# A change to a kernel

A Trainium2 kernel in raw Bass. Each change is traced through the code before it is run; then its result is given, and at the end why.

## The inputs

From the reference program:

~~~python
D_MODEL = 1024
BATCH = 1
SEQ = 512
DEPTH = 2
HEAD_DIM = 64
N_HEADS_MOBA = 8
N_HEADS_DIL = 8
N_HEADS_EVEN = N_HEADS_MOBA + N_HEADS_DIL
EVEN_WIDTH = N_HEADS_EVEN * HEAD_DIM
MOBA_BLOCK = 256
MOBA_TOPK = 3
MOBA_Q_CHUNK = 32
DIL_PAIRS = ((128, 1), (512, 4), (2048, 16))
N_HEADS_DIFF = 8
DIFF_HEAD_DIM = 64
DIFF_WIDTH = N_HEADS_DIFF * 2 * DIFF_HEAD_DIM
DIFF_Q_BLOCK = 128
DIFF_EPS = 1e-5
D_FF = 2816
CONV_WIDTH = 3
ROPE_THETA = 10000.0
NORM_EPS = 1e-6
N_EVEN = (DEPTH + 1) // 2
N_ODD = DEPTH // 2
f32 = jnp.float32
RET_HEADS = 4
RET_QK_DIM = 128
RET_V_DIM = 256
MLSTM_HEADS = 4
MLSTM_QK_DIM = 128
MLSTM_V_DIM = 256
CONV_WIDTH_2 = 4
CHUNK = 128
D_FF_2 = -(-8 * D_MODEL // (3 * 256)) * 256
ROPE_BASE = 10000.0
NORM_EPS_2 = 1e-5
DEEPNORM_ALPHA = (2 * DEPTH) ** 0.25
DEEPNORM_BETA = (8 * DEPTH) ** -0.25
RET_QK = RET_HEADS * RET_QK_DIM
RET_V = RET_HEADS * RET_V_DIM
ML_QK = MLSTM_HEADS * MLSTM_QK_DIM
ML_V = MLSTM_HEADS * MLSTM_V_DIM
def setup_inputs(seed=0):
    out = dict(first_inputs(seed))
    for name, value in second_inputs(seed + 1).items():
        if name != "x":
            out[name + "_2"] = value
    return out
def setup_inputs(seed=0):
    import zlib
    import numpy as np
    out = dict(_drawn_inputs(seed))
    spreads = {}
    factors = {'odd_lambda_q1': 3.726,
     'odd_lambda_k2': 8.0,
     'b_merge_2': 8.0,
     'conv_b_2': 8.0,
     'ret_norm_g_2': 36.179,
     'mlstm_norm_g_2': 34.876}
    for name, (base, spread) in spreads.items():
        noise = np.random.default_rng([zlib.crc32(name.encode()), seed]).standard_normal(out[name].shape)
        drawn = base * np.exp(spread * noise) if base else spread * noise
        out[name] = __import__('jax').numpy.asarray(drawn.astype(out[name].dtype))
    for name, factor in factors.items():
        out[name] = (out[name] * factor).astype(out[name].dtype)
    return out
~~~

## The kernel

This version passes the check below. Parts that the changes do not touch are left out, as marked.

~~~python
import math
from contextlib import ExitStack
import numpy as np
import concourse.bass as bass
from concourse import mybir
from concourse.alu_op_type import AluOpType as ALU
F32 = mybir.dt.float32
F32R = mybir.dt.float32r
BF16 = mybir.dt.bfloat16
ACT = mybir.ActivationFunctionType
AX_X = mybir.AxisListType.X
P = 128
S = 512
D = 1024
DT = D // P
TB = S // P
# ... lines 17 to 22 left out
DEPTH = 2
# ... lines 24 to 92 left out
            fm("w_gate_up_2", l, D, c, c + 256)
            fm("w_gate_up_2", l, D, D_FF + c, D_FF + c + 256)
        side_by_side(beside_norm)
        fm("w_down_2", l, D_FF, 0, D)
    return out
RAW, HL = 3, 4
SUMSQ, SUM, SPREAD, SPARE = 4, 5, 6, 7
ON_POOL = 6
# ... lines 101 to 106 stand in the diff
UNIT_AT = np.cumsum([0] + [u[3] * u[5] * P for u in UNITS]).tolist()
class Flows:
    def __init__(self, make):
        self.make, self.sems, self.count, self.at, self.final = make, {}, {}, {}, False
    def sem(self, flow):
        if flow not in self.sems:
            self.sems[flow] = self.make(flow)
# ... lines 114 to 116 left out
    def mark(self, flow, *keys, by=1):
        self.count[flow] = self.count.get(flow, 0) + by
        for key in keys:
            self.at[flow, key] = self.count[flow]
        return self.sem(flow), by
    def after(self, flow, key):
        value = self.at.get((flow, key), 0)
        assert value or not self.final, (flow, key)
        return self.sem(flow), value
class Counting:
    def matmul(self, *a, **k):
        return self
# ... lines 129 to 133 left out
        self.engine, self.passed = engine, {}
    def wait_ge(self, sem, value):
        if value > self.passed.get(sem.name, 0):
            self.passed[sem.name] = value
            self.engine.wait_ge(sem, value)
class Memory:
    def __init__(self, nc, banks):
        self.banks = banks
        self.bank = [banks[:, b * S:(b + 1) * S] for b in range(8)]
# ... lines 143 to 152 left out
        self.scr = [at(f"scratch{i}", [P, S], F32, big + 88 * K + 2 * K * i) for i in range(4)]
# ... lines 154 to 167 left out
        self.tally = small("diagonals", S)
# ... lines 169 to 171 left out
        for st in "ed":
# ... lines 173 to 217 left out
class Panels:
    def __init__(self, next_unit):
        self.next_unit, self.turn = next_unit, 0
    def fm(self, tiles, k_tiles, tile0=0, beside=None, within={}, hold_last=False):
        units = -(-k_tiles // 4)
        for panel in range(tiles // 2):
# ... lines 224 to 234 left out
    def tm_in_halves(self, beside, late=False):
        for group in range(4 * DT):
            panel, half, kt = group // (2 * DT), group // DT % 2, group % DT
# ... lines 238 to 246 left out
        for _ in beside:
            pass
    def tm(self, beside):
        for panel in range(2):
# ... lines 251 to 255 left out
        for _ in beside:
# ... lines 257 to 260 left out
        self.st, self.beside_product, self.pairs, self.turns = st, True, 0, 0
# ... lines 262 to 308 left out
def pe_program(e, fl, m):
    w = Once(e)
    mark, after, bank = fl.mark, fl.after, m.bank
    freed = [None] * 8
    at = {"unit": 0, "turn": 0}
    def bank_is_free(b):
        if freed[b]:
            w.wait_ge(*after(*freed[b]))
    def unit_is_split():
        u = at["unit"]
        at["unit"] += 1
        w.wait_ge(*after("w_hi", u))
# ... lines 321 to 345 stand in the diff
            f0 = tile0 + 2 * panel
            kt = 0
            while kt < k_tiles:
                u = unit_is_split()
                nk = UNITS[u][3]
                wh = m.w_hi[u % HL][:, 0:nk * 256].rearrange("p (k c) -> p k c", k=nk)
                wl = m.w_lo[u % HL][:, 0:nk * 256].rearrange("p (k c) -> p k c", k=nk)
                if split_end and panel == tiles // 2 - 1 and k_tiles - kt <= 6:
                    tile_by_tile(st, f0, banks, kt, k_tiles, hi, lo, u)
                    break
                for k in range(nk):
                    if (panel, kt) in ahead_of:
                        ahead_of[panel, kt]()
                    w.wait_ge(*after(ready[0], (ready[2], kt)))
                    w.wait_ge(*after(ready[1], (ready[2], kt)))
                    for step, (wt, a) in enumerate(((wh, hi), (wh, lo), (wl, hi))):
                        for j, b in enumerate(banks):
# ... lines 363 to 371 stand in the diff
                if in_third and panel == 2:
# ... lines 373 to 379 stand in the diff
        banks = []
        for _ in panels:
            banks.append([2 * (at["turn"] % 2), 2 * (at["turn"] % 2) + 1])
            at["turn"] += 1
        def products(p, u, k, kt, step):
            weight, a = ((m.w_hi, m.h_hi), (m.w_lo, m.h_hi), (m.w_hi, m.h_lo))[step]
            w.wait_ge(*after(ready[step // 2], (ready[2], kt)))
            for j, b in enumerate(banks[p]):
                if kt == 0 and step == 0:
                    bank_is_free(b)
                mm = e.matmul(bank[b][:, :], weight[u % HL][:, :].rearrange("p (k c) -> p k c", k=4)[:, k, j * P:(j + 1) * P],
                              a[:, kt, :], start=kt == 0 and step == 0, stop=kt == DT - 1 and step == 2)
            return mm
        units = [unit_is_split(), unit_is_split()]
        for k in range(4):
            for step in range(3):
                for p, u in enumerate(units):
                    mm = products(p, u, k, k, step)
                    if k == 3 and step == 2:
                        mm.then_inc(*mark("gemm", ("unit", u)))
        for p, (st, f0, evacuated) in enumerate(panels):
            u = unit_is_split()
            for k in range(4):
                for step in range(3):
                    mm = products(p, u, k, 4 + k, step)
            mm.then_inc(*mark("gemm", ("unit", u), ("tile", st, f0), ("tile", st, f0 + 1)))
            for j, b in enumerate(banks[p]):
                freed[b] = evacuated(f0 + j)
    def gemm_tm(st, hi, lo, ready, evacuated, beside):
        for panel in range(2):
            for kt0 in range(0, DT, 2):
# ... lines 411 to 413 left out
                for k in range(2):
# ... lines 415 to 417 left out
                    for pair in ((0, 1), (2, 3)):
                        for step, (a, wt) in enumerate(((hi, wh), (lo, wh), (hi, wl))):
                            for t in pair:
                                if kt == 0 and step == 0:
                                    bank_is_free(t)
                                mm = e.matmul(bank[t][:, :], a[:, kt, t * P:(t + 1) * P], wt[:, k, :],
                                              start=kt == 0 and step == 0, stop=kt == DT - 1 and step == 2)
                                if step == 2 and kt == DT - 1:
                                    keys = [("tm", st, panel, t)] + [("unit", u)] * (t == 3)
                                    mm.then_inc(*mark("gemm", *keys))
                                    freed[t] = evacuated(panel, t)
                if kt != DT - 1:
                    mm.then_inc(*mark("gemm", ("unit", u)))
                next(beside, None)
        for _ in beside:
            pass
    def gemm_tm_in_halves(st, hi, lo, ready, evacuated, beside):
        units = {}
        for group in range(4 * DT):
            panel, half, kt = group // (2 * DT), group // DT % 2, group % DT
            if half == 0 and kt % 2 == 0:
                units[kt // 2] = unit_is_split()
            u = units[kt // 2]
# ... lines 441 to 443 left out
            for step, (a, wt) in enumerate(((hi, wh), (lo, wh), (hi, wl))):
                for b in (0, 1):
                    t = 2 * half + b
                    if kt == 0 and step == 0:
                        bank_is_free(b)
                    mm = e.matmul(bank[b][:, :], a[:, kt, t * P:(t + 1) * P], wt, start=kt == 0 and step == 0,
                                  stop=kt == DT - 1 and step == 2)
                    if kt == DT - 1 and step == 2:
                        mm.then_inc(*mark("gemm", ("tm", st, panel, t), *[("unit", u)] * (t == 3)))
                        freed[b] = evacuated(panel, t)
            if half and kt % 2 and kt != DT - 1:
                mm.then_inc(*mark("gemm", ("unit", u)))
            for _ in range(STEPS_AFTER[group]):
                next(beside, None)
        for _ in beside:
            pass
    def keep_clock(n):
        w.wait_ge(*after("masks", 0))
# ... lines 462 to 476 stand in the diff
    def flush_tally(st):
        w.wait_ge(*after("sq_tally", (st, 7)))
        sum_square(m.tally, True, True, (st, 7))
        freed[SUMSQ] = ("root", st)
    def spread_columns(b, first):
        for tb in range(TB):
            mm = e.matmul(bank[b][:, tb * P:(tb + 1) * P], every_column(m.stats[:, first + tb:first + tb + 1]), m.ident[:, :],
                          start=tb == 0, stop=True, skip_group_check=True)
        return mm
    def spread_inverse(st):
        w.wait_ge(*after("r_col", st))
        bank_is_free(SPREAD)
        spread_columns(SPREAD, 208).then_inc(*mark("spread", st))
    def spread_for_products(st):
        spread_inverse(st)
        freed[SPREAD] = ("r_bc", st)
    def attention(st):
        q, k, v, prob, prob_t = m.q[st], m.k[st], m.v[st], m.prob[st], m.prob_t[st]
        results = 2 if st == "e" else 1
        banks = AttentionBanks(st)
        def scores(g, i):
            b = banks.scores()
            width = (i + 1) * P
            for c in range(2):
                bank_is_free(b[c])
# ... lines 502 to 530 left out
        def head_squares(n):
# ... lines 532 to 534 left out
            for tb in range(TB):
                mm = e.matmul(bank[b][:, tb:tb + 1], m.scr[4 + n % 2][:, tb * P:(tb + 1) * P], m.ones[:, 0:1],
                              start=tb == 0, stop=True, skip_group_check=True)
            mm.then_inc(*mark("headsq", n))
            freed[b] = ("head_sums", n)
        def finish_heads(f0, f1):
            yield
            for f in range(f0, f1):
                yield
                b = banks.turn()
                w.wait_ge(*after("head_inv", f0))
# ... lines 546 to 577 left out
        banks.beside_product = False
# ... lines 579 to 581 left out
    def ffn(tag, st, conv):
        ready = ("h_hi", "h_lo", st)
        for panel in range(FT // 2):
            first = conv and panel == 0
            if not conv and panel == 0:
                gemm_two_panels(ready, [("g" + tag, 0, lambda f: ("gate_act", (tag, f))), ("v" + tag, 0, lambda f: ("value_in", (tag, f)))])
                continue
            gemm_fm("g" + tag, 2, DT, m.h_hi, m.h_lo, ready, lambda f: ("gate_in" if conv else "gate_act", (tag, f)), 2 * panel,
                    beside=(lambda: flush_tally(st)) if first else None,
                    after_panel=(lambda: spread_for_products(st)) if first else None)
            gemm_fm("v" + tag, 2, DT, m.h_hi, m.h_lo, ready, lambda f: ("value_in", (tag, f)), 2 * panel)
        gemm_fm("dn" + tag, DT, FT, m.hid_hi[int(tag)], m.hid_lo[int(tag)], ("hid_hi", "hid_lo", tag), lambda f: ("x_new", ("dn" + tag, f)),
                in_third=None if conv else lambda: centre("r" + str(int(tag) - 1), "dn" + tag), split_end=tag != "0")
    def centre(st, gemm):
        w.wait_ge(*after("x_tally", (gemm, 3)))
        bank_is_free(SUM)
        e.matmul(bank[SUM][:, :], m.ones[:, :], m.tally[:, :], start=True, stop=True).then_inc(*mark("x_sum", st))
        freed[SUM] = ("centre", st)
    for layer, st in enumerate("ed"):
        rest = attention(st)
        gemm_fm(st + "o", DT, DT, m.o_hi[st], m.o_lo[st], ("o_hi", "o_lo", st), lambda f: ("x_new", (st + "o", f)), beside=rest)
        ffn(str(layer), f"f{layer}", True)
# ... lines 604 to 632 stand in the diff
            keep_clock(7)
        else:
            for b, row in ((0, 212), (1, 208)):
                bank_is_free(b)
                spread_columns(b, row).then_inc(*mark("row_again", (st, b)))
    for layer in range(DEPTH):
        L = str(layer)
        st = "r" + L
        ready = ("h_hi", "h_lo", st)
        def products(kind, h, score_banks, prepare_banks):
            if kind == "m":
                b = prepare_banks[h % 2]
                w.wait_ge(*after("row_max", L))
                w.wait_ge(*after("tables_in", "select" + L))
                bank_is_free(b)
                e.matmul(bank[b][:, :], m.select[:, h * P:(h + 1) * P], m.row[1][layer][0:NH2, :],
                         start=True, stop=True).then_inc(*mark("row_spread", (L, h)))
                freed[b] = ("gates", (L, h))
            yield
            if kind == "r":
                q_h, k_h = m.rq[layer][:, h, :], m.rk[layer][:, h, :]
                w.wait_ge(*after("roped", (L, h)))
                w.wait_ge(*after("roped", (L, NH2 + h)))
            else:
                q_h, k_h = m.mqk[layer][:, h, :], m.mqk[layer][:, NH2 + h, :]
                w.wait_ge(*after("mqk", (L, h)))
                w.wait_ge(*after("mqk", (L, NH2 + h)))
            for sb in range(TB):
                b, width = score_banks[sb % len(score_banks)], (TB - sb) * P
                bank_is_free(b)
                e.matmul(bank[b][:, 0:width], k_h[:, sb * P:(sb + 1) * P], q_h[:, sb * P:S],
                         start=True, stop=True).then_inc(*mark("scores", (kind + L, h, sb)))
                freed[b] = ("weighted", (kind + L, h, sb))
                if sb % 2:
                    yield
# ... lines 668 to 718 left out
        def gate_parts():
            bank_is_free(2)
            for kt in range(DT):
                rows = slice(kt % 4 * 32, kt % 4 * 32 + 32)
                w.wait_ge(*after("x_shifted" if layer else "x_normed", (st, kt)))
                g = e.matmul(bank[2][rows, :], m.p("w_if" + L, kt * 32, 32), m.x[:, kt, :], start=kt < 4, stop=kt >= 4,
                             skip_group_check=True)
# ... lines 726 to 742 left out
        for tb in range(TB):
            e.transpose(bank[6][:, tb * 4:tb * 4 + 4], m.row[2][layer][R, tb * P:(tb + 1) * P], m.ident[R, R])
        w.wait_ge(*after("row_floor", L))
        for tb in range(TB):
            t1 = e.transpose(bank[6][:, 16 + tb * 4:20 + tb * 4], m.row[0][layer][R, tb * P:(tb + 1) * P], m.ident[R, R])
        t1.then_inc(*mark("row_columns", L))
        freed[6] = ("floor", L)
# ... lines 750 to 769 left out
        for panel in range(DT // 2):
# ... lines 771 to 773 left out
        for panel in range(DT // 2):
# ... lines 775 to 782 left out
def act_program(e, fl, m, x_in):
    w = Once(e)
    mark, after, bank, scr, stats = fl.mark, fl.after, m.bank, m.scr, m.stats
    at = {"unit": 0, "split": 0}
    def split_unit():
        u = at["split"]
        if u < N_UNITS:
            n = UNITS[u][3] * UNITS[u][5]
            w.wait_ge(*after(f"raw_landed{u % RAW}", u))
            if u >= HL:
                w.wait_ge(*after("gemm", ("unit", u - HL)))
            e.activation(m.w_hi[u % HL][:, 0:n], m.raw[u % RAW][:, 0:n], ACT.Copy).then_inc(*mark("w_hi", u))
            at["split"] += 1
    def next_unit():
        while at["split"] < min(at["unit"] + HL, N_UNITS):
            split_unit()
        at["unit"] += 1
    walk = Panels(next_unit)
    def square(st, f):
        if f == 0:
            e.activation(m.tally[:, :], m.x[:, 0, :], ACT.Square).then_inc(*mark("squared", (st, 0)))
            return
        if f >= 3:
            w.wait_ge(*after("sq_tally", (st, f - 2)))
        e.activation(scr[4 + f % 2][:, :], m.x[:, f, :], ACT.Square).then_inc(*mark("squared", (st, f)))
    def root(st, eps, summed):
        w.wait_ge(*after("sumsq", summed))
        e.activation(stats[:, 208:212], bank[SUMSQ][:, 0:TB], ACT.Sqrt, bias=m.eps[:, eps:eps + 1],
                     scale=1.0 / D).then_inc(*mark("root", st))
    def copy_inverse(st):
        w.wait_ge(*after("spread", st))
        e.activation(m.r_bc[:, :], bank[SPREAD][:, :], ACT.Copy).then_inc(*mark("r_bc", st))
    def load_root_table():
        e.activation(stats[:, 248:249], m.ones[:, 0:1], ACT.Sqrt)
    def residual(gemm, st, k_tiles, gain, beside=None):
        for tiles in walk.fm(DT, k_tiles, beside=beside, hold_last=not gain):
            if not gain and tiles[0][0] == DT - 2:
                load_root_table()
            if gain:
                for f, _ in tiles:
# ... lines 823 to 828 stand in the diff
        prob, prob_t, v = m.prob[st], m.prob_t[st], m.v[st]
        results = 2 if st == "e" else 1
        def exp(g, i):
            width = (i + 1) * P
            for c in range(2):
                n = 2 * g + c
                p = prob[n % len(prob)][:, TRQ[i]:TRQ[i] + width]
# ... lines 836 to 838 left out
        def transpose(g, kb, c):
            b = banks.turn()
# ... lines 841 to 845 left out
        def values(g):
            b = banks.values(g)
# ... lines 848 to 855 left out
            e.activation(scr[4 + g % 2][:, :], m.q[st][:, g, :], ACT.Square).then_inc(*mark("o_sq", g))
        def finish_heads(f0, f1):
# ... lines 858 to 864 left out
        finishing, scored, banks = iter(()), None, AttentionBanks(st)
# ... lines 866 to 892 left out
        for _ in walk.fm(DT, DT):
# ... lines 894 to 898 left out
        for panel, (_, t) in walk.tm_in_halves(under_values(steps, do)):
# ... lines 900 to 902 left out
        banks.beside_product = False
# ... lines 904 to 907 left out
        for f, _ in tiles:
            w.wait_ge(*after(made, (tag, f)))
            e.activation(m.hid_hi[int(tag)][:, f, :], scr[2 + f % 2][:, :], ACT.Copy).then_inc(*mark("hid_hi", (tag, f)))
    def conv_ffn(tag, st):
# ... lines 912 to 923 left out
        for panel in range(FT // 2):
            first = panel == 0
# ... lines 926 to 936 left out
    def ffn(tag, beside):
        for panel in range(FT // 2):
            next(beside, None)
            for tiles in walk.fm(2, DT, 2 * panel):
                for f, b in tiles:
                    w.wait_ge(*after("gemm", ("tile", "g" + tag, f)))
# ... lines 943 to 947 left out
    def layer_norm(st, gemm, k_tiles, shift, split):
# ... lines 949 to 952 left out
        def centred_square(f, s):
            e.activation(scr[s][:, :], m.x[:, f, :], ACT.Square).then_inc(*mark("centred_sq", (st, f)))
        def squares_four_five():
            for f in (4, 5):
                w.wait_ge(*after("x_new", (gemm, f)))
                centred_square(f, f)
        for tiles in walk.fm(DT, k_tiles, within={2: centre, 3: squares_four_five}, hold_last=True):
            if tiles[0][0] == 4:
# ... lines 961 to 970 stand in the diff
        w.wait_ge(*after("var", st))
        e.activation(stats[:, 208:212], stats[:, 220:224], ACT.Sqrt, bias=m.eps[:, 1:2]).then_inc(*mark("root", st))
        next_unit()
        if split:
            for f in range(DT):
                w.wait_ge(*after("x_normed", (st, f)))
                e.activation(m.h_hi[:, f, :], m.x[:, f, :], ACT.Identity, bias=m.p(shift, f)).then_inc(*mark("h_hi", (st, f)))
# ... lines 978 to 1021 left out
        for tb in range(TB):
# ... lines 1023 to 1054 left out
        for panel in range(DT // 2):
            for tiles in walk.fm(2, DT, 2 * panel):
                for f, b in tiles:
                    w.wait_ge(*after("gemm", ("tile", ("rg" if kind == "r" else "mo") + L, f)))
# ... lines 1059 to 1067 left out
        for tiles in walk.fm(2, DT, 2 * panel):
            for f, b in tiles:
                w.wait_ge(*after("gemm", ("tile", ("ga" if kind == "r" else "gb") + L, f)))
# ... lines 1071 to 1090 left out
    for n, st in enumerate("ed"):
# ... lines 1092 to 1097 left out
    for f in range(DT):
        w.wait_ge(*after("x_normed", ("r0", f)))
        e.activation(m.h_hi[:, f, :], m.x[:, f, :], ACT.Copy).then_inc(*mark("h_hi", ("r0", f)))
# ... lines 1101 to 1103 left out
        for tiles in walk.fm(DT, DT):
            for f, b in tiles:
                w.wait_ge(*after("gemm", ("tile", "qk" + L, f)))
# ... lines 1107 to 1111 left out
        for _ in shifting:
            pass
        for panel in walk.tm(early_weights()):
# ... lines 1115 to 1126 left out
        z, _, a_row, _ = [t[layer] for t in m.row]
# ... lines 1128 to 1136 left out
        for tiles in walk.fm(DT, DT):
            for f, b in tiles:
                w.wait_ge(*after("gemm", ("tile", "mqk" + L, f)))
# ... lines 1140 to 1154 left out
        for panel in walk.tm(early_gates()):
# ... lines 1156 to 1163 left out
        for panel in range(DT // 2):
# ... lines 1165 to 1168 left out
        for panel in range(DT // 2):
# ... lines 1170 to 1177 left out
def dve_program(e, fl, m):
    w = Once(e)
    mark, after, bank, scr, stats = fl.mark, fl.after, m.bank, m.scr, m.stats
    at = {"unit": 0, "split": 0}
    swapped = []
    def split_unit():
        u = at["split"]
        if u < N_UNITS:
# ... lines 1186 to 1189 left out
            at["split"] += 1
    def next_unit():
        while at["split"] < min(at["unit"] + HL, N_UNITS):
            split_unit()
        at["unit"] += 1
    walk = Panels(next_unit)
    def inverse_root(st):
        r_col = stats[:, 208:212]
        w.wait_ge(*after("root", st))
        e.reciprocal(r_col, r_col).then_inc(*mark("r_col", st))
    def tally_square(st, f):
        w.wait_ge(*after("squared", (st, f)))
        if f > 1:
            w.wait_ge(*after("sq_tally", (st, f - 1)))
# ... lines 1204 to 1210 stand in the diff
                    tally_square(st, 6)
            if gain:
                for f, _ in tiles:
                    low_part(st, f, gain)
# ... lines 1215 to 1220 stand in the diff
            for f in range(4):
                w.wait_ge(*after("x_new", (gemm, f)))
                e.tensor_tensor(m.x[:, f, :], m.x[:, f, :], m.r_bc[:, :], ALU.add).then_inc(*mark("centred", (st, f)))
            for f in range(4, DT):
                e.scalar_tensor_tensor(m.x[:, f, :], m.x[:, f, :], ALPHA, m.r_bc[:, :],
                                       ALU.mult, ALU.add).then_inc(*mark("prepared", (st, f)))
        def add_x(f, first=False):
            w.wait_ge(*after("x_new", (gemm, f)))
            if first:
                if f == 5:
                    w.wait_ge(*after("x_sum", st))
            else:
                w.wait_ge(*after("x_tally", (gemm, f - 1)))
            e.tensor_tensor(m.tally[:, :], m.x[:, f - 1, :] if first else m.tally[:, :], m.x[:, f, :],
                            ALU.add).then_inc(*mark("x_tally", (gemm, f)))
        def add_square(f, s):
            w.wait_ge(*after("centred_sq", (st, f)))
            if f > 1:
                w.wait_ge(*after("sq_sum", (st, f - 1)))
            e.tensor_tensor(scr[0][:, :], scr[0][:, :], scr[s][:, :], ALU.add).then_inc(*mark("sq_sum", (st, f)))
# ... lines 1241 to 1248 stand in the diff
                                           ALU.mult, ALU.add).then_inc(*mark("x_new", (gemm, f)))
                else:
                    w.wait_ge(*after("prepared", (st, f)))
                    e.tensor_tensor(m.x[:, f, :], m.x[:, f, :], bank[b][:, :], ALU.add).then_inc(*mark("x_new", (gemm, f)))
                if f in (1, 5):
                    add_x(f, first=True)
                elif f > 1 and f != 4:
# ... lines 1256 to 1265 left out
    def add_swapped():
        for key, f, dst, sin in swapped:
# ... lines 1268 to 1271 left out
            e.tensor_tensor(dst, dst, sw[:, :], ALU.add).then_inc(*mark("roped", (key, f)))
# ... lines 1273 to 1275 left out
        for f, _ in tiles:
# ... lines 1277 to 1280 left out
    def attention(st):
        q, k, v, prob, prob_t = m.q[st], m.k[st], m.v[st], m.prob[st], m.prob_t[st]
        results = 2 if st == "e" else 1
        def rope(key, dst, scale, beside, first):
            for tiles in walk.fm(DT, DT, beside=beside):
                if first:
                    first()
                    first = None
                for f, b in tiles:
                    w.wait_ge(*after("gemm", ("tile", key, f)))
# ... lines 1291 to 1298 left out
        def scores(g, i):
            for c, b in enumerate(banks.scores()):
# ... lines 1301 to 1309 left out
                e.tensor_tensor_reduce(prob[n % len(prob)][:, TRQ[i]:TRQ[i] + width], bank[b][:, 0:width], m.mask_row(st, g, width),
                                       -1.0, 3e38, ALU.add, ALU.min, m.col(n, 0, i)).then_inc(*mark("neg_max", (st, n, i)))
# ... lines 1312 to 1326 left out
        def normalise(g, i):
# ... lines 1328 to 1333 left out
            else:
                e.scalar_tensor_tensor(p0, p1, m.col(n + 1, 2, i), p0, ALU.mult, ALU.add).then_inc(*mark("normed", (st, n, i)))
# ... lines 1336 to 1346 left out
        def head_squares(n):
# ... lines 1348 to 1350 left out
            e.scalar_tensor_tensor(stats[:, 128 + TB * n:128 + TB * (n + 1)], bank[b][:, 0:TB], 1.0 / P,
                                   stats[:, 160 + TB * n:160 + TB * (n + 1)], ALU.mult, ALU.add).then_inc(*mark("head_sums", n))
# ... lines 1353 to 1371 left out
        def lambdas():
# ... lines 1373 to 1377 left out
            e.tensor_reduce(stats[:, 200:202], scr[4][:, 0:2 * HD].rearrange("p (a b) -> p a b", a=2),
                            AX_X, ALU.add).then_inc(*mark("lam_sums", 0))
# ... lines 1380 to 1383 left out
            e.tensor_scalar(stats[:, 205:206], stats[:, 204:205], -LAMBDA_INIT, None, ALU.add).then_inc(*mark("lam", 0))
            e.tensor_scalar(stats[:, 206:207], m.p("subln"), 1.0 - LAMBDA_INIT, None, ALU.mult).then_inc(*mark("subln_gain", 0))
        finishing, banks = iter(()), AttentionBanks(st)
# ... lines 1387 to 1421 left out
        for panel, (t, _) in walk.tm_in_halves(beside_values(steps), late=True):
# ... lines 1423 to 1425 left out
        banks.beside_product = False
# ... lines 1427 to 1443 left out
            w.wait_ge(*after("gemm", ("tile", gemm + tag, f)))
# ... lines 1445 to 1451 left out
        for f, _ in tiles:
# ... lines 1453 to 1456 left out
        for panel in range(FT // 2):
# ... lines 1458 to 1470 left out
        for panel in range(FT // 2):
# ... lines 1472 to 1475 left out
                    w.wait_ge(*after("gemm", ("tile", "v" + tag, f)))
# ... lines 1477 to 1482 left out
                hidden_low(tag, tiles)
    def layer_norm(st, gain, shift, split):
        def recentre(f):
            e.tensor_tensor(m.x[:, f, :], m.x[:, f, :], bank[SUM][:, :], ALU.add).then_inc(*mark("recentred", (st, f)))
        w.wait_ge(*after("sumsq", (st, "squares")))
        w.wait_ge(*after("mean_sq", st))
        e.scalar_tensor_tensor(stats[:, 220:224], m.sums(SUMSQ), 1.0 / D, stats[:, 216:220],
# ... lines 1490 to 1496 stand in the diff
        for f in range(DT + 1 if split else ON_POOL):
            if f == 2:
                next_unit()
            if f < DT:
                w.wait_ge(*after("recentred", (st, f)))
                e.scalar_tensor_tensor(m.x[:, f, :], m.x[:, f, :], m.p(gain, f), bank[SPREAD][:, :],
                                       ALU.mult, ALU.mult).then_inc(*mark("x_normed", (st, f)))
            if f + ahead < (DT if split else ON_POOL):
                recentre(f + ahead)
            if f and split:
                g = f - 1
                w.wait_ge(*after("h_hi", (st, g)))
                e.scalar_tensor_tensor(m.h_lo[:, g, :], m.x[:, g, :], m.p(shift, g), f32(m.h_hi[:, g, :]),
                                       ALU.add, ALU.subtract).then_inc(*mark("h_lo", (st, g)))
# ... lines 1511 to 1517 left out
    def values_low(panel):
        for t in range(TB):
            columns = slice(panel * 512, (panel + 1) * 512)
# ... lines 1521 to 1523 left out
    def weights(h, blocks, score_banks):
        for sb in blocks:
# ... lines 1526 to 1552 left out
        for tb in blocks:
# ... lines 1554 to 1569 left out
    def products(h, score_banks, prepare_banks):
        w.wait_ge(*after("row_spread", (L, h)))
        if h:
            w.wait_ge(*after("gates", (L, h - 1)))
        e.tensor_tensor(m.r_bc[:, :], bank[prepare_banks[h % 2]][:, :], m.causal_t_bf, ALU.add).then_inc(*mark("gate_mask", (L, h)))
        yield
        for sb in range(TB):
            width = (TB - sb) * P
            w.wait_ge(*after("gates", (L, h)))
            w.wait_ge(*after("scores", ("m" + L, h, sb)))
            if h >= 2:
                w.wait_ge(*after("outputs", ("m" + L, h - 2, TB - 1)))
            e.scalar_tensor_tensor(m.sm_m[h % 2][layer][:, TRI[sb]:TRI[sb] + width], bank[score_banks[sb % 2]][:, 0:width], DK ** -0.5,
                                   m.gates_t[layer][:, TRI[sb]:TRI[sb] + width],
                                   ALU.mult, ALU.mult).then_inc(*mark("weighted", ("m" + L, h, sb)))
            if sb % 2:
                yield
# ... lines 1587 to 1606 left out
    def gate_rows():
# ... lines 1608 to 1617 left out
        e.tensor_tensor_scan(big_f, lf, z, 0.0, ALU.add, ALU.add).then_inc(*mark("row_sum", L))
# ... lines 1619 to 1627 left out
    def mqk_taps(tiles):
        for back in (1, 2, 3):
            for f, _ in tiles:
                t, u = scr[f % 2], scr[2 + f % 2]
                w.wait_ge(*after(f"mqk_tap{4 - back}", (L, f)))
                e.scalar_tensor_tensor(t[:, back:S], u[:, 0:S - back], m.p("mconv_w" + L, (3 - back) * DT + f), t[:, back:S],
                                       ALU.mult, ALU.add).then_inc(*mark(f"mqk_tap{3 - back}", (L, f)))
# ... lines 1635 to 1651 left out
        for panel in range(DT // 2):
# ... lines 1653 to 1657 left out
        for _ in walk.fm(2, DT, 2 * panel):
            pass
        for tiles in walk.fm(2, DT, 2 * panel):
            for f, b in tiles:
                w.wait_ge(*after("gemm", ("tile", "pr" + L, f)))
# ... lines 1663 to 1665 left out
    def merge_mlstm(panel):
        for _ in walk.fm(2, DT, 2 * panel):
            pass
        for tiles in walk.fm(2, DT, 2 * panel):
            for f, b in tiles:
                w.wait_ge(*after("gemm", ("tile", "pm" + L, f)))
# ... lines 1672 to 1676 left out
            for f, _ in tiles:
                t = scr[2 + f % 2]
                w.wait_ge(*after("merged_m", (L, f)))
                e.tensor_tensor(t[:, :], t[:, :], m.y_ret[layer][:, f, :], ALU.add).then_inc(*mark("mix_sum", (L, f)))
# ... lines 1681 to 1697 left out
    for n, st in enumerate("ed"):
# ... lines 1699 to 1703 left out
    w.wait_ge(*after("spread", "r0"))
    for f in range(DT + 1):
        if f == 2:
            next_unit()
        if f < DT:
            w.wait_ge(*after("x_new", ("dn1", f)))
            e.scalar_tensor_tensor(m.x[:, f, :], m.x[:, f, :], m.p("final_norm", f), bank[SPREAD][:, :],
                                   ALU.mult, ALU.mult).then_inc(*mark("x_normed", ("r0", f)))
        if f:
            g = f - 1
            w.wait_ge(*after("h_hi", ("r0", g)))
            e.tensor_tensor(m.h_lo[:, g, :], m.x[:, g, :], f32(m.h_hi[:, g, :]), ALU.subtract).then_inc(*mark("h_lo", ("r0", g)))
    for layer in range(DEPTH):
# ... lines 1717 to 1719 left out
        for tiles in walk.fm(DT, DT):
            times_cos(L, tiles, turned, rope, "rope_copy")
        for panel in walk.tm(begin_retention()):
# ... lines 1723 to 1726 left out
        for tiles in walk.fm(DT, DT):
# ... lines 1728 to 1732 left out
        for panel in walk.tm(begin()):
# ... lines 1734 to 1745 left out
        e.tensor_tensor(stats[:, 32:48], stats[:, 0:32].rearrange("p (c two) -> p c two", two=2)[:, :, 1], wide,
                        ALU.add).then_inc(*mark("m_var", L))
        normalise_heads("m")
        gated("r")
        for panel in range(DT // 2):
            merge_ret(panel)
        gated("m")
        for panel in range(DT // 2):
# ... lines 1754 to 1759 left out
def pool_program(e, fl, m, params, tables):
    w = Once(e)
    mark, after, scr = fl.mark, fl.after, m.scr
# ... lines 1763 to 1770 left out
    for n, st in enumerate("ed"):
        if n:
            w.wait_ge(*after("gemm", ("tile", "dn0", DT - 1)))
        e.dma_start(m.rope[st][:, :], table(tables, "rope64")).then_inc(*mark("tables_in", ("rope", st), by=16))
        rows = [table(tables, "mask_rows")[:, i * S:(i + 1) * S] for i in range(2)]
        w.wait_ge(*after("sumsq", (st, 7)))
# ... lines 1777 to 1779 left out
        else:
            e.dma_start(m.tally[:, :], rows[0]).then_inc(*mark("mask_rows_in", 2, by=16))
            for f0, f1 in HEAD_BATCHES.values():
                inv_head = m.stats[:, 128 + TB * f0:128 + TB * f1]
                w.wait_ge(*after("head_sums", f1 - 1))
                e.tensor_tensor(inv_head, inv_head, m.eps[:, 2:3].to_broadcast([P, TB * (f1 - f0)]), ALU.pow).then_inc(*mark("head_inv", f0))
    for layer in range(DEPTH):
        L = str(layer)
        w.wait_ge(*after("gemm", ("tile", f"dn{1 + layer}", DT - 1)))
# ... lines 1789 to 1793 left out
    last = f"r{DEPTH}"
    w.wait_ge(*after("row_copy", (last, 0)))
    for f in range(ON_POOL, DT):
        e.tensor_tensor(m.x[:, f, :], m.x[:, f, :], m.r_bc[:, :], ALU.add).then_inc(*mark("recentred_pool", (last, f)))
    w.wait_ge(*after("row_copy", (last, 1)))
    for f in range(ON_POOL, DT):
        w.wait_ge(*after("recentred_pool", (last, f)))
        e.tensor_tensor(m.x[:, f, :], m.x[:, f, :], scr[3][:, :], ALU.mult).then_inc(*mark("scaled_pool", (last, f)))
def sp_program(e, fl, m, weights, x_in, y_out):
    w = Once(e)
    mark, after, scr = fl.mark, fl.after, m.scr
# ... lines 1805 to 1821 left out
    def swap(key, copied, half, before):
        for tiles in walk.fm(DT, DT):
            for f, _ in tiles:
# ... lines 1825 to 1830 left out
                for p0 in range(0, P, half):
                    p1 = p0 ^ half
                    d = e.dma_start(scr[2 + i][p0:p0 + half, :], scr[i][p1:p1 + half, :])
                    last = [(key, f)] if p0 + half == P else []
                    d.then_inc(*mark(f"halves_swapped{i}", *last, by=16))
    def through(tiles, k_tiles):
        for _ in walk.fm(tiles, k_tiles):
            pass
    for _ in range(RAW):
# ... lines 1840 to 1842 left out
    for _ in range(RAW):
        load_unit()
    for st in "ed":
        swap(st + "q", "rope_t", HD // 2, None)
        swap(st + "k", "rope_t", HD // 2, st + "q")
        for _ in walk.tm(iter(())):
# ... lines 1849 to 1854 left out
        for _ in walk.tm(iter(())):
            pass
        through(DT, DT)
        for _ in walk.tm(iter(())):
            pass
        for _ in range(7):
# ... lines 1861 to 1869 left out
        m = Memory(nc, ctx.enter_context(nc.psum_tensor("banks", [P, 8 * S], F32)))
# ... lines 1871 to 1881 left out
        for engine in (on_pe, on_act, on_dve, on_pool, on_sp):
# ... lines 1883 to 1930 left out
    for name, layer, k0, nk, c, w in weight_units():
# ... lines 1932 to 1937 left out
    tiles = lambda v: v.reshape(-1, P).T
# ... lines 1939 to 1972 left out
~~~

## The check

Each version is built for the chip and then run in the instruction-level simulator with its race detector on. The run must end, and the outputs must be finite and agree with the reference within bounds. A version can fail by a data race, a semaphore race, a deadlock, NaN or inf, wrong values, a read of memory that it has not written, or a refusal by the build. The simulator fills memory that was never written with NaN and refuses most reads of bytes that still belong to an earlier tile.

## Change 1, to the kernel above

~~~diff
--- before.py
+++ after.py
@@ -101,6 +101,7 @@
 LAST_ORDER = (0, 1, 2, 3, 6, 4, 5, 7)
 WIDE = 64
 X_ON_SP = 5
+HALVES = (slice(0, S // 2), slice(S // 2, S))
 K = 1024
 UNITS = weight_units()
 N_UNITS = len(UNITS)
@@ -321,25 +322,31 @@
         w.wait_ge(*after("w_lo", u))
         return u
     def tile_by_tile(st, f0, banks, kt0, k_tiles, hi, lo, u):
-        units, kt = [], kt0
+        units, kt, half_banks = [], kt0, (2 - banks[0], 3 - banks[0])
         while kt < k_tiles:
             if units:
                 u = unit_is_split()
             units.append((u, kt, UNITS[u][3]))
             kt += UNITS[u][3]
-        for j, b in enumerate(banks):
+        def products(j, b, tokens):
             for u, kt, nk in units:
                 wh, wl = (t[u % HL][:, 0:nk * 256].rearrange("p (k c) -> p k c", k=nk) for t in (m.w_hi, m.w_lo))
                 for k in range(nk):
                     for step, (wt, a) in enumerate(((wh, hi), (wh, lo), (wl, hi))):
-                        mm = e.matmul(bank[b][:, :], wt[:, k, j * P:(j + 1) * P], a[:, kt + k, :],
-                                      start=False, stop=kt + k == k_tiles - 1 and step == 2)
-                if j:
-                    mm.then_inc(*mark("gemm", ("unit", u), *[("tile", st, f0 + 1)] * (kt + nk == k_tiles)))
-            if not j:
-                mm.then_inc(*mark("gemm", ("tile", st, f0)))
+                        mm = e.matmul(bank[b][:, tokens], wt[:, k, j * P:(j + 1) * P], a[:, kt + k, tokens],
+                                      start=bool(j) and kt + k == kt0 and step == 0, stop=kt + k == k_tiles - 1 and step == 2)
+            return mm
+        products(0, banks[0], slice(0, S)).then_inc(*mark("gemm", ("tile", st, f0)))
+        for i, b in enumerate(half_banks):
+            bank_is_free(b)
+            done = products(1, b, HALVES[i])
+            if not i:
+                done.then_inc(*mark("gemm", ("half", st, f0 + 1)))
+            freed[b] = ("x_new", (st, f0 + 1) if i else (st, f0 + 1, 0))
+        done.then_inc(*mark("gemm", ("tile", st, f0 + 1), *[("unit", u) for u, _, _ in units]))
     def gemm_fm(st, tiles, k_tiles, hi, lo, ready, evacuated, tile0=0, beside=None, after_panel=None,
                 in_third=None, split_end=False, first=0, ahead_of={}):
+        last_whole = next(kt for kt in range(3, k_tiles, 4) if k_tiles - 1 - kt <= 6) if split_end else None
         for panel in range(first, tiles // 2):
             banks = [2 * (at["turn"] % 2), 2 * (at["turn"] % 2) + 1]
             at["turn"] += 1
@@ -363,9 +370,11 @@
                             if kt == 0 and step == 0:
                                 bank_is_free(b)
                             mm = e.matmul(bank[b][:, :], wt[:, k, j * P:(j + 1) * P], a[:, kt, :],
-                                          start=kt == 0 and step == 0, stop=kt == k_tiles - 1 and step == 2)
+                                          start=kt == 0 and step == 0,
+                                          stop=step == 2 and (kt == k_tiles - 1 or j == 1 and panel == tiles // 2 - 1 and kt == last_whole))
                     kt += 1
-                mm.then_inc(*mark("gemm", ("unit", u), *[("tile", st, f0 + j) for j in range(2) if kt == k_tiles]))
+                mm.then_inc(*mark("gemm", ("unit", u), *[("tile", st, f0 + j) for j in range(2) if kt == k_tiles],
+                                  *[("part", st, f0 + 1)] * (panel == tiles // 2 - 1 and kt - 1 == last_whole)))
                 if beside:
                     beside()
                     beside = None
@@ -373,7 +382,7 @@
                     in_third()
                     in_third = None
             for j, b in enumerate(banks):
-                freed[b] = evacuated(f0 + j)
+                freed[b] = ("x_part", (st, f0 + 1)) if split_end and j and panel == tiles // 2 - 1 else evacuated(f0 + j)
             if after_panel and panel == 0:
                 after_panel()
     def gemm_two_panels(ready, panels):
@@ -462,15 +471,15 @@
         bank_is_free(SPARE)
         for _ in range(n):
             e.matmul(bank[SPARE][:, :], m.ident_bf, m.causal_t_bf, start=True, stop=True)
-    def sum_square(tile, first, last, *keys):
+    def sum_square(tile, first, last, *keys, blocks=range(TB)):
         w.wait_ge(*after("small_in", 2))
         bank_is_free(SUMSQ)
-        for tb in range(TB):
+        for tb in blocks:
             mm = e.matmul(bank[SUMSQ][:, tb:tb + 1], tile[:, tb * P:(tb + 1) * P], m.ones[:, 0:1],
                           start=first and tb == 0, stop=last, skip_group_check=True)
         mm.then_inc(*mark("sumsq", *keys))
-    def token_sums(b, tile):
-        for tb in range(TB):
+    def token_sums(b, tile, blocks):
+        for tb in blocks:
             mm = e.matmul(bank[b][:, tb * WIDE:(tb + 1) * WIDE], tile[:, tb * P:(tb + 1) * P], m.ones[:, 0:WIDE],
                           start=tb == 0, stop=True, skip_group_check=True)
         return mm
@@ -604,29 +613,32 @@
     w.wait_ge(*after("sq_tally", ("r0", 6)))
     bank_is_free(SUMSQ)
     sum_square(m.tally, True, False, ("r0", "tally"))
+    w.wait_ge(*after("squared", ("r0", 7, 0)))
+    sum_square(m.scr[5], False, True, ("r0", 7, 0), blocks=(0, 1))
+    w.wait_ge(*after("squared", ("r0", 7)))
+    sum_square(m.scr[5], False, True, ("r0", 7), blocks=(2, 3))
+    freed[SUMSQ] = ("root", "r0")
     keep_clock(2)
-    w.wait_ge(*after("squared", ("r0", 7)))
-    sum_square(m.scr[5], False, True, ("r0", 7))
-    freed[SUMSQ] = ("root", "r0")
-    keep_clock(3)
     spread_inverse("r0")
     freed[SPREAD] = ("x_normed", ("r0", DT - 1))
     keep_clock(6)
     def layer_norm(st, gemm, clock_after):
-        keep_clock(6)
+        w.wait_ge(*after("x_tally", (gemm, 7, 0)))
+        bank_is_free(SPREAD)
+        token_sums(SPREAD, m.tally, (0, 1))
+        w.wait_ge(*after("sq_sum", (st, 7, 0)))
+        bank_is_free(SUMSQ)
+        token_sums(SUMSQ, m.scr[0], (0, 1))
         w.wait_ge(*after("x_tally", (gemm, 7)))
-        bank_is_free(SPREAD)
-        token_sums(SPREAD, m.tally).then_inc(*mark("sumsq", (st, "sum")))
+        token_sums(SPREAD, m.tally, (2, 3)).then_inc(*mark("sumsq", (st, "sum")))
         w.wait_ge(*after("sq_sum", (st, 7)))
-        bank_is_free(SUMSQ)
-        token_sums(SUMSQ, m.scr[0]).then_inc(*mark("sumsq", (st, "squares")))
+        token_sums(SUMSQ, m.scr[0], (2, 3)).then_inc(*mark("sumsq", (st, "squares")))
         freed[SUMSQ] = ("var", st)
         freed[SPREAD] = ("mean_sq", st)
         w.wait_ge(*after("mean", st))
         bank_is_free(SUM)
         spread_columns(SUM, 212).then_inc(*mark("mean_row", st))
         freed[SUM] = ("recentred", (st, DT - 1 if clock_after else ON_POOL - 1))
-        keep_clock(1)
         spread_inverse(st)
         freed[SPREAD] = ("x_normed", (st, DT - 1 if clock_after else ON_POOL - 1))
         if clock_after:
@@ -823,6 +835,13 @@
                     w.wait_ge(*after("x_new", (gemm, f)))
                     e.activation(m.h_hi[:, f, :], m.x[:, f, :], ACT.Copy, scale=m.p(gain, f)).then_inc(*mark("h_hi", (st, f)))
             for f, _ in tiles:
+                if st == "r0" and f == DT - 1:
+                    w.wait_ge(*after("sq_tally", (st, f - 2)))
+                    for i, half in enumerate(HALVES):
+                        w.wait_ge(*after("x_new", (gemm, f) if i else (gemm, f, 0)))
+                        e.activation(scr[5][:, half], m.x[:, f, half], ACT.Square).then_inc(
+                            *mark("squared", (st, f) if i else (st, f, 0)))
+                    continue
                 w.wait_ge(*after("x_new", (gemm, f)))
                 square(st, f)
     def attention(st):
@@ -961,10 +980,14 @@
                 for f in range(4):
                     w.wait_ge(*after("centred", (st, f)))
                     centred_square(f, f)
-        for f in (6, 7):
-            w.wait_ge(*after("x_new", (gemm, f)))
-            w.wait_ge(*after("sq_sum", (st, f - 5)))
-            centred_square(f, f - 5)
+        w.wait_ge(*after("x_new", (gemm, 6)))
+        w.wait_ge(*after("sq_sum", (st, 1)))
+        centred_square(6, 1)
+        w.wait_ge(*after("sq_sum", (st, 2)))
+        for i, half in enumerate(HALVES):
+            w.wait_ge(*after("x_new", (gemm, 7) if i else (gemm, 7, 0)))
+            e.activation(scr[2][:, half], m.x[:, 7, half], ACT.Square).then_inc(
+                *mark("centred_sq", (st, 7) if i else (st, 7, 0)))
         w.wait_ge(*after("sumsq", (st, "sum")))
         e.activation(stats[:, 212:216], m.sums(SPREAD), ACT.Copy, scale=-1.0 / D).then_inc(*mark("mean", st))
         e.activation(stats[:, 216:220], m.sums(SPREAD), ACT.Square, scale=1.0 / D).then_inc(*mark("mean_sq", st))
@@ -1204,7 +1227,16 @@
         e.tensor_tensor(m.tally[:, :], m.tally[:, :], scr[4 + f % 2][:, :], ALU.add).then_inc(*mark("sq_tally", (st, f)))
     def residual(gemm, st, k_tiles, gain=None, beside=None):
         for tiles in walk.fm(DT, k_tiles, beside=beside, hold_last=st == "r0"):
+            if st == "r0" and tiles[1][0] == DT - 1:
+                last_part(gemm, tiles[1][1])
             for f, b in tiles:
+                if st == "r0" and f == DT - 1:
+                    w.wait_ge(*after("x_part", (gemm, f)))
+                    for i, half in enumerate(HALVES):
+                        w.wait_ge(*after("gemm", ("tile" if i else "half", gemm, f)))
+                        e.tensor_tensor(m.x[:, f, half], m.x[:, f, half], bank[(b ^ 2) - 1 + i][:, half], ALU.add).then_inc(
+                            *mark("x_new", (gemm, f) if i else (gemm, f, 0)))
+                    continue
                 w.wait_ge(*after("gemm", ("tile", gemm, f)))
                 e.tensor_tensor(m.x[:, f, :], m.x[:, f, :], bank[b][:, :], ALU.add).then_inc(*mark("x_new", (gemm, f)))
                 if st == "r0" and f == 6:
@@ -1215,6 +1247,10 @@
             for f, _ in tiles:
                 if f and (st != "r0" or f < 6):
                     tally_square(st, f)
+    def last_part(gemm, b):
+        f = DT - 1
+        w.wait_ge(*after("gemm", ("part", gemm, f)))
+        e.tensor_tensor(m.x[:, f, :], m.x[:, f, :], bank[b][:, :], ALU.add).then_inc(*mark("x_part", (gemm, f)))
     def centred_residual(gemm, st, k_tiles):
         def centre():
             w.wait_ge(*after("centre", st))
@@ -1241,8 +1277,29 @@
         def squares_four_five():
             add_square(4, 4)
             add_square(5, 5)
+        def halves_of_last(b):
+            f = DT - 1
+            for i, half in enumerate(HALVES):
+                w.wait_ge(*after("gemm", ("tile" if i else "half", gemm, f)))
+                w.wait_ge(*after("x_part", (gemm, f)))
+                e.tensor_tensor(m.x[:, f, half], m.x[:, f, half], bank[(b ^ 2) - 1 + i][:, half], ALU.add).then_inc(
+                    *mark("x_new", (gemm, f) if i else (gemm, f, 0)))
+                w.wait_ge(*after("x_tally", (gemm, f - 1)))
+                w.wait_ge(*after("x_new", (gemm, f) if i else (gemm, f, 0)))
+                e.tensor_tensor(m.tally[:, half], m.tally[:, half], m.x[:, f, half], ALU.add).then_inc(
+                    *mark("x_tally", (gemm, f) if i else (gemm, f, 0)))
+                w.wait_ge(*after("centred_sq", (st, f) if i else (st, f, 0)))
+                w.wait_ge(*after("sq_sum", (st, f - 1)))
+                e.tensor_tensor(scr[0][:, half], scr[0][:, half], scr[2][:, half], ALU.add).then_inc(
+                    *mark("sq_sum", (st, f) if i else (st, f, 0)))
         for tiles in walk.fm(DT, k_tiles, within={2: centre, 3: squares_four_five}, hold_last=True):
+            if tiles[1][0] == DT - 1:
+                w.wait_ge(*after("prepared", (st, DT - 1)))
+                last_part(gemm, tiles[1][1])
             for f, b in tiles:
+                if f == DT - 1:
+                    halves_of_last(b)
+                    continue
                 w.wait_ge(*after("gemm", ("tile", gemm, f)))
                 if f < 4:
                     e.scalar_tensor_tensor(m.x[:, f, :], m.x[:, f, :], ALPHA, bank[b][:, :],
@@ -1490,7 +1547,7 @@
                                ALU.mult, ALU.subtract).then_inc(*mark("var", st))
         inverse_root(st)
         w.wait_ge(*after("mean_row", st))
-        ahead = 2 if split else 3
+        ahead = 1 if split else 3
         for f in range(ahead):
             recentre(f)
         w.wait_ge(*after("spread", st))
~~~

### Trace

1. Hunks in order.
 - `HALVES`: two 256-column slices.
 - `tile_by_tile`: the last column tile goes to two `half_banks`, one per token half, with new keys "half" and both "unit" keys at the end.
 - `gemm_fm`: `last_whole`, an earlier stop, a "part" key, and `freed` set to "x_part".
 - `sum_square` and `token_sums`: a `blocks` argument.
 - PE r0 tail and `layer_norm`: split sums, `keep_clock` calls removed.
 - ACT `residual` and `layer_norm`: the square of tile 7 in halves (scr[5], scr[2]).
 - DVE `residual`, `last_part`, `halves_of_last`: x[7], tally and scr[0] in halves.
 - DVE `layer_norm`: `ahead` 2 becomes 1.

2. Shapes of the split. D_FF is 2816, and D_FF_2 = 11*256 = 2816, so in the down products k_tiles is 22 in units of 4,4,4,4,4,2. `tile_by_tile` starts at the first unit boundary with 22 - kt <= 6, so kt0 = 16. `last_whole` is the first of 3,7,11,15 with 21 - kt <= 6, so 15. At the end of that unit kt is 16 and `kt - 1 == last_whole` holds, so the "part" key rides on the matmul with j = 1, step 2, k tile 15. That is the last write to banks[1], whose stop is set there. With `split_end` false, `last_whole` is None and no comparison matches.

3. Do PE and DVE name the same half banks? For banks (0,1), `(2 - banks[0], 3 - banks[0])` is (2,3), and DVE with b = 1 computes `(b ^ 2) - 1 + i` = 2, 3. For banks (2,3), PE has (0,1) and DVE with b = 3 has 0, 1. They agree.

4. Accumulation. `products(0, ...)` keeps start False on banks[0], which in the down products holds k tiles 0..15. In each half bank start is set once, at kt0 (16 there), step 0. The Trainium skill (PSUM) says this clears the whole bank's bits; no other group is open there. Half bank 0 gets columns 0:256 and DVE reads `bank[...][:, half]` with the same slice; half bank 1 gets 256:512. No unwritten column is read. In the down products the sum is k 0..15 from `last_part` plus 16..21 from the halves.

5. Are the half banks free? Panel 2 (tiles 4,5) used that pair, leaving `freed` as x_new 4 and x_new 5. `bank_is_free(b)` waits for each just before its first matmul. Could this new wait form a cycle? DVE evacuates tiles 4 and 5 in panel 2's body, before it walks panel 3. Those adds need gemm tiles 4 and 5 and "prepared", and the x_sum on which "prepared" rests is issued by PE in panel 2. Nothing there needs panel 3's last units. No cycle.

6. Unit release is later: both units are freed only with the final matmul. If a splitter reaches the split that reuses a slot of these units before its last-panel work, it waits for PE. PE needs only x_new 4 and 5 and units already split; it does not need x_part to finish. The wait ends. The `hold_last` lines are left out, but either placement closes this way.

7. Bank collisions. While DVE reads banks[1] in `last_part`, PE writes banks[0], then the half banks. While DVE reads banks[0] for tile 6, PE is in the half banks. "half" permits reading half bank 0 while PE is in half bank 1. All are distinct banks.
 The next users wait on x_new 6 for banks[0], x_part for banks[1], x_new (7,0) and x_new 7 for the halves. The PE names `("x_part", (st, f0 + 1))` use the gemm name, as does DVE's mark. The banks match.

8. DVE r0, last panel. `last_part` waits "part", adds, and marks x_part. Tile 6 follows, with `tally_square(st, 6)` visible before f = 7. ACT reaches square 6 after x_new 6 and sq_tally 4, both available. For f = 7, DVE waits x_part, then "half" and "tile", so the same-engine read-after-write on x[7] is covered. The skill warns that order alone does not make that safe; here a semaphore does. `continue` skips nothing needed, since tile 7 was not tallied in r0 before.

9. ACT r0, f = 7: scr[5] held square 5, and `after("sq_tally", (st, f - 2))` is sq_tally 5, its reader. Each half waits its own x_new. PE waits sq_tally 6, sums tally with start on block 0, then adds scr[5] blocks 0,1 after squared (7,0) and blocks 2,3 after squared 7. `start=first and tb == 0` is False for both, so they accumulate on the columns of the first pass. Keys `("r0", 7)` remain for the root, and `freed[SUMSQ]` is set after all four blocks.

10. Centred path, last panel. `prepared` 7 is waited before `last_part`, so x[7] holds ALPHA*x plus the centre row. In `halves_of_last`, i = 0 waits "half", x_part, then x_tally 6, x_new (7,0), then centred_sq (7,0) and sq_sum 6. ACT's half waits x_new (7,0), and scr[2] was released by sq_sum 2. DVE issues x_new (7,0) before waiting for ACT, so no circle. i = 1 repeats this on the other 256 columns.

11. Where is sq_sum 6 made? The lines after `elif f > 1 and f != 4:` are left out. If `add_square(6, 1)` stands in the per-tile body, tile 6 reaches it before f = 7, and the new `continue` drops only tile 7's copy. If it stood after the tile loop, the wait would come first and tile 7 would be added twice. The diff leaves those lines alone while supplying tile 7's square itself, which the per-tile form explains, but no printed line settles it. This stays a residual risk.

12. PE `layer_norm`. x_tally (7,0) admits reads of tally columns 0:256; sq_sum (7,0) admits scr[0] columns 0:256. DVE's second-half writes touch 256:512, so the ranges are disjoint. In `token_sums`, start is on tb 0 only; blocks 2,3 write other 64-column strips with bits clear and overwrite. Matmuls complete in program order per the skill's TensorE page, so the mark on the second call covers the first. ACT reads SPREAD after "sum" while PE writes SUMSQ, a different bank.

13. Removed `keep_clock` calls. They took waits on masks and SPARE only. The data matmuls that follow have their own waits: x_tally, sq_sum, mean, r_col. Nothing relied on the dropped ones.

14. `ahead` = 1: recentre(0) comes first, then each trip f normalises f and recentres f + 1, up to 7 at f = 6. At f = 7, `8 < 8` is false. Every f waits its "recentred" key. recentre(7) overwrites x[7] only after mean_row, which follows x_tally 7; ACT's second read of x[7] ended before centred_sq 7, which DVE waited. No race.

15. Legality: the DVE adds take one PSUM input and one SBUF input, fp32. The PE operands are column slices of the same buffers. One new semaphore, x_part, is added.

16. No fault was found in the printed lines. The riskiest new access is the PE write into the half banks, closed by `bank_is_free(b)` on x_new 4 and 5. The remaining doubt is the unprinted place of tile 6's square; a misplacement there would first show as a hang. The forecast is a pass.

Verdict before the run: it passes the check (chance of passing: 82 in 100).

### Result

The version passed the check. It also gave the right result on a Trainium2 chip.

## Why change 1 passed

A near version failed with a data race:

~~~text
PsumBankConflict: PSUM bank conflict (core 0): DVE READ(banks) and the earlier PE WRITE(banks) both use PSUM bank 3, partitions 0-31, and nothing orders them: the earlier instruction is PE instruction #5282 and engine DVE is only synchronized with PE instructions through #5264.
Prior Instruction I-16917 :  PE Matmult out=[dt.float32@banks_set+1792:[[4096, 128], [1, 256]]] in=[dt.float32r@hid_hi_1_107_set+11008:[[11264, 128], [1, 256]], dt.float32r@w_lo3_62_set+384:[[1024, 128], [1, 128]]] start_tensor_calc=False stop_tensor_calc=True tile_size=(128, 128) tile_position=(0, 0)  update:S[gemm]++1
[cut]
~~~

From that version to this one (the hunks that bear on the fault; 3 others are left out):

~~~diff
--- before.py
+++ after.py
@@ -323,5 +323,5 @@
         return u
     def tile_by_tile(st, f0, banks, kt0, k_tiles, hi, lo, u):
-        units, kt = [], kt0
+        units, kt, half_banks = [], kt0, (2 - banks[0], 3 - banks[0])
         while kt < k_tiles:
             if units:
@@ -329,15 +329,20 @@
             units.append((u, kt, UNITS[u][3]))
             kt += UNITS[u][3]
-        def products(j, tokens):
+        def products(j, b, tokens):
             for u, kt, nk in units:
                 wh, wl = (t[u % HL][:, 0:nk * 256].rearrange("p (k c) -> p k c", k=nk) for t in (m.w_hi, m.w_lo))
                 for k in range(nk):
                     for step, (wt, a) in enumerate(((wh, hi), (wh, lo), (wl, hi))):
-                        mm = e.matmul(bank[banks[j]][:, tokens], wt[:, k, j * P:(j + 1) * P], a[:, kt + k, tokens],
-                                      start=False, stop=bool(j) or kt + k == k_tiles - 1 and step == 2, skip_group_check=bool(j))
+                        mm = e.matmul(bank[b][:, tokens], wt[:, k, j * P:(j + 1) * P], a[:, kt + k, tokens],
+                                      start=bool(j) and kt + k == kt0 and step == 0, stop=kt + k == k_tiles - 1 and step == 2)
             return mm
-        products(0, slice(0, S)).then_inc(*mark("gemm", ("tile", st, f0)))
-        products(1, HALVES[0]).then_inc(*mark("gemm", ("half", st, f0 + 1)))
-        products(1, HALVES[1]).then_inc(*mark("gemm", ("tile", st, f0 + 1), *[("unit", u) for u, _, _ in units]))
+        products(0, banks[0], slice(0, S)).then_inc(*mark("gemm", ("tile", st, f0)))
+        for i, b in enumerate(half_banks):
+            bank_is_free(b)
+            done = products(1, b, HALVES[i])
+            if not i:
+                done.then_inc(*mark("gemm", ("half", st, f0 + 1)))
+            freed[b] = ("x_new", (st, f0 + 1) if i else (st, f0 + 1, 0))
+        done.then_inc(*mark("gemm", ("tile", st, f0 + 1), *[("unit", u) for u, _, _ in units]))
     def gemm_fm(st, tiles, k_tiles, hi, lo, ready, evacuated, tile0=0, beside=None, after_panel=None,
                 in_third=None, split_end=False, first=0, ahead_of={}):
@@ -369,5 +374,6 @@
                                           stop=step == 2 and (kt == k_tiles - 1 or j == 1 and panel == tiles // 2 - 1 and kt == last_whole))
                     kt += 1
-                mm.then_inc(*mark("gemm", ("unit", u), *[("tile", st, f0 + j) for j in range(2) if kt == k_tiles]))
+                mm.then_inc(*mark("gemm", ("unit", u), *[("tile", st, f0 + j) for j in range(2) if kt == k_tiles],
+                                  *[("part", st, f0 + 1)] * (panel == tiles // 2 - 1 and kt - 1 == last_whole)))
                 if beside:
                     beside()
@@ -1222,9 +1228,12 @@
     def residual(gemm, st, k_tiles, gain=None, beside=None):
         for tiles in walk.fm(DT, k_tiles, beside=beside, hold_last=st == "r0"):
+            if st == "r0" and tiles[1][0] == DT - 1:
+                last_part(gemm, tiles[1][1])
             for f, b in tiles:
                 if st == "r0" and f == DT - 1:
+                    w.wait_ge(*after("x_part", (gemm, f)))
                     for i, half in enumerate(HALVES):
                         w.wait_ge(*after("gemm", ("tile" if i else "half", gemm, f)))
-                        e.tensor_tensor(m.x[:, f, half], m.x[:, f, half], bank[b][:, half], ALU.add).then_inc(
+                        e.tensor_tensor(m.x[:, f, half], m.x[:, f, half], bank[(b ^ 2) - 1 + i][:, half], ALU.add).then_inc(
                             *mark("x_new", (gemm, f) if i else (gemm, f, 0)))
                     continue
@@ -1239,4 +1248,8 @@
                 if f and (st != "r0" or f < 6):
                     tally_square(st, f)
+    def last_part(gemm, b):
+        f = DT - 1
+        w.wait_ge(*after("gemm", ("part", gemm, f)))
+        e.tensor_tensor(m.x[:, f, :], m.x[:, f, :], bank[b][:, :], ALU.add).then_inc(*mark("x_part", (gemm, f)))
     def centred_residual(gemm, st, k_tiles):
         def centre():
~~~

The easiest place to break was the overlap of DVE's add of token half 0 with PE's products for half 1. `half_banks` is `(2 - banks[0], 3 - banks[0])`, so each half gets its own bank, and `bank[(b ^ 2) - 1 + i]` reads the same one. The "half" increment thus admits a read of a bank PE has finished.

In the near version both halves went to `bank[banks[j]]` and DVE read `bank[b][:, half]`. The message's PE write is at banks offset 1792 = 3*512 + 256, the second half of bank 3, with `hid_hi_1` at 11008 = 21*512 + 256, the last k tile. DVE was synchronized through #5264. #5282 is 18 matmuls later, 6 k tiles times 3 steps, so #5264 is likely the "half" matmul. The DVE read is likely the first-half add in `residual`, since `hid_hi_1` belongs to dn1.

Disjoint columns do not help. The message and the Trainium skill (PSUM) state the rule by bank and partition quadrant, not by address.

In the down products, those for k tiles 0 to 15 stay in `banks[1]`. `last_part` takes them after "part", whose matmul is the last write there in this panel.

The trace in hindsight. The forecast was right. Step 7 decided it: "half" permits the read because PE is by then in the other half bank, matched by step 3's bank sums.

Step 15 is false in "The DVE adds take one PSUM input and one SBUF input": the tally and `scr[0]` adds in `halves_of_last` take two SBUF inputs, all over full 128 partitions from the same start.

Step 11 rested on left-out lines for tile 6's square; the pass settles that no hang or wrong value arises there. Step 2's unit sizes and step 6's `hold_last` also rested on left-out lines.

To carry over. When a matmul output is split so that a vector engine reads one part while the tensor engine still writes the other, check that the parts lie in different PSUM banks (or quadrants), since disjoint columns of one bank still conflict.
